# A change to a kernel

A Trainium2 kernel in raw Bass for eight cores. Each change is traced through the code before it is run; then its result is given, and at the end why.

## The inputs

From the reference program:

~~~python
D_MODEL = 1024
BATCH = 1
SEQ = 2048
DEPTH = 1
HEAD_DIM = 64
W_A = D_MODEL // 4
W_B = D_MODEL // 2
W_C = D_MODEL // 4
NH_A = W_A // HEAD_DIM
NH_B = W_B // HEAD_DIM
NG_C = 4
G_C = W_C // NG_C
N_HEADS_TOTAL = NH_A + NH_B + W_C // HEAD_DIM
MIX_WIDTH = W_A + W_B + W_C
IN_COLS = 2 * W_A + 3 * W_B + W_C
CHUNK = 128
SB_BLOCK = 128
POOL_WINDOWS = (2, 4, 8, 16)
D_FF = ((8 * D_MODEL // 3) + 127) // 128 * 128
CONV_WIDTH = 3
EPS = 1e-6
kernel_name = "hybrid_sgu_stickbreak_pool_convffn"
_drawn_inputs = setup_inputs
def setup_inputs(seed: int = 0) -> dict:
    key = jax.random.key(seed)
    ks = jax.random.split(key, 16)
    f32 = jnp.float32
    def nrm(k, shape, scale):
        return jax.random.normal(k, shape, f32) * scale
    return {
        "x": nrm(ks[0], (BATCH, SEQ, D_MODEL), 1.0),
        "norm1_g": 1.0 + nrm(ks[1], (DEPTH, D_MODEL), 0.05),
        "w_in": nrm(ks[2], (DEPTH, D_MODEL, IN_COLS), D_MODEL ** -0.5),
        "sgu_norm_g": 1.0 + nrm(ks[3], (DEPTH, W_A), 0.05),
        "sgu_w": nrm(ks[4], (DEPTH, NH_A, CHUNK, CHUNK), 0.05),
        "sgu_b": 1.0 + nrm(ks[5], (DEPTH, NH_A, CHUNK), 0.05),
        "pool_w": nrm(ks[6], (DEPTH, NG_C, G_C, G_C), G_C ** -0.5),
        "pool_scale": 1.0 + nrm(ks[7], (DEPTH, W_C), 0.05),
        "mix_norm_g": 1.0 + nrm(ks[8], (DEPTH, MIX_WIDTH), 0.05),
        "w_o": nrm(ks[9], (DEPTH, MIX_WIDTH, D_MODEL), MIX_WIDTH ** -0.5),
        "norm2_g": 1.0 + nrm(ks[10], (DEPTH, D_MODEL), 0.05),
        "w_up": nrm(ks[11], (DEPTH, D_MODEL, 2 * D_FF), D_MODEL ** -0.5),
        "conv_w": nrm(ks[12], (DEPTH, CONV_WIDTH, 2 * D_FF), CONV_WIDTH ** -0.5),
        "conv_b": nrm(ks[13], (DEPTH, 2 * D_FF), 0.01),
        "w_down": nrm(ks[14], (DEPTH, D_FF, D_MODEL), D_FF ** -0.5),
        "final_g": 1.0 + nrm(ks[15], (D_MODEL,), 0.05),
    }
def setup_inputs(seed=0):
    import zlib
    import numpy as np
    out = dict(_drawn_inputs(seed))
    spreads = {}
    factors = {'sgu_norm_g': 8.0, 'sgu_b': 7.794, 'pool_scale': 3.039, 'conv_b': 8.0}
    for name, (base, spread) in spreads.items():
        noise = np.random.default_rng([zlib.crc32(name.encode()), seed]).standard_normal(out[name].shape)
        drawn = base * np.exp(spread * noise) if base else spread * noise
        out[name] = __import__('jax').numpy.asarray(drawn.astype(out[name].dtype))
    for name, factor in factors.items():
        out[name] = (out[name] * factor).astype(out[name].dtype)
    return out
~~~

## The kernel

This version passes the check below. Parts that the changes do not touch are left out, as marked.

~~~python
from contextlib import ExitStack
import concourse.bass as bass
from concourse import mybir
F32 = mybir.dt.float32
F32R = mybir.dt.float32r
BF16 = mybir.dt.bfloat16
ACT = mybir.ActivationFunctionType
ALU = mybir.AluOpType
AX_X = mybir.AxisListType.X
P = 128
NCORES = 8
S, D = 2048, 1024
KD = D // P
# ... lines 14 to 21 left out
NT = S // TW
# ... lines 23 to 38 left out
FIRST = [min(n for n, u in enumerate(UNITS) if u[0] == T) for T in range(NT)]
LAST = [max(n for n, u in enumerate(UNITS) if u[0] == T) for T in range(NT)]
# ... lines 41 to 45 left out
X_OWN, X_PREV = NT + 1, NT
SQ_TILES = (X_OWN, NT - 1, X_PREV)
EXTRAS = [("p", 0), ("p", 1), ("u", 0), ("u", 1), ("v", 0), ("v", 1)]
NUP = 4
W_Q, W_UP, W_CTX, W_K, W_V, W_END = 0, 8, 16, 20, 28, 36
# ... lines 51 to 61 left out
XQ = 4
KQ = KD // XQ
# ... lines 64 to 68 left out
def k_job(J):
    T, part = NT - 1 - J // 4, J % 4
    return (T, 2 * (J // 4) + part) if part < 2 else None
def v_job(J):
    T, part = NT - 1 - J // 4, J % 4
    return (T, part - 2, 2 * (J // 4) + part - 2) if part >= 2 else None
def half_jobs(n):
    T, s = step_in_tile(n)
    if T is None:
# ... lines 78 to 80 left out
def x_quarters(n):
    T, s = step_in_tile(n)
    if T is None or T < 2:
        return []
    q = s - (1 if T >= HALF else 2)
    return [(T - 2, q)] if 0 <= q < XQ else []
def place_of(X):
    return {X_OWN: 0, NT - 1: 1, X_PREV: 2}.get(X, X_OWN - X)
def job_before(n):
    for J, half in half_jobs(n - 1):
        if half:
            return J
    return None
def sums_of(r):
    return [i for i, (unit, _) in enumerate(SUMS) if unit == r]
def sums_before(n):
    return len([i for i, (unit, _) in enumerate(SUMS) if unit < n])
def sum_index(T, h):
    return next(i for i, (r, head) in enumerate(SUMS) if UNITS[r][0] == T and head == h)
def unit_index(T, h):
    return next(n for n, (tile, heads) in enumerate(UNITS) if tile == T and (h in heads or heads == h))
def x_step(n):
    T, s = step_in_tile(n)
    return (T - 2, s) if T is not None and T >= 2 else (None, None)
# ... lines 105 to 125 left out
def split_products(pe, out, parts, first=True, last=True):
    n = len(parts)
    for i, (sh, sl, mh, ml) in enumerate(parts):
# ... lines 129 to 178 left out
    at = dict(zip((n for n, _, _ in attention), starts(a0, attention)))
# ... lines 180 to 254 left out
def build(nc, io):
    m = memory(nc)
    with ExitStack() as ctx:
# ... lines 258 to 274 left out
        stat_done, mean_done, pow_done, spread_done, bc_done, rbc_done, own_done = (
            sem(n) for n in ("stat_done", "mean_done", "pow_done", "spread_done", "bc_done", "rbc_done", "own_done"))
# ... lines 277 to 281 left out
        scores_done, keep_done, gate_done, carry_in, scan_done, carried, weighted, here_ready = (
            sem(n) for n in ("scores_done", "keep_done", "gate_done", "carry_in", "scan_done", "carried", "weighted", "here_ready"))
# ... lines 284 to 290 left out
        sguw_ready, window_step, window_mean, pooled_done = sem("sguw_ready"), sem("window_step"), sem("window_mean"), sem("pooled_done")
# ... lines 292 to 319 left out
        def x_squares(X):
            return m["xo_sq"] if X == X_OWN else m["xp_sq"] if X == X_PREV else m["xk_sq"]
        def quarter(X, q):
            return XQ * place_of(X) + q
        def x_own(part, k):
            return two((m["xo_hi"] if part == 0 else m["xo_lo"])[:, k, :])[:, :, PADW:PW]
        def v_tokens(c, k):
# ... lines 327 to 330 left out
            return x_high(X_PREV)[:, k, cols], x_low(X_PREV)[:, k, cols]
# ... lines 332 to 335 left out
        def w_home(w, part):
# ... lines 337 to 341 left out
            if w < W_K:
                return m["wc_" + name][:, 2 * (w - W_CTX):2 * (w - W_CTX) + 2]
            return (m["wk_" + name] if w < W_V else m["wv_" + name])[:, (w - W_K) % KD]
# ... lines 345 to 401 left out
        def _(sp):
            def load_x(X, q):
                i = quarter(X, q)
                if i >= 2:
                    sp.wait_ge(xhi_done, i - 1)
                    sp.wait_ge(xlo_done, i - 1)
                    sp.wait_ge(xsq_done, min(i - 1, len(SQ_TILES) * XQ))
                src = io["x_first"][q] if X == X_OWN else io["x_prev"][q] if X == X_PREV else io["x_tiles"][X, q]
                sp.dma_start(m["x_raw"][:, q % 2, 0:KQ * x_width(X)], src).then_inc(xr_loaded[q % 2], 16)
# ... lines 411 to 419 left out
            def move_k(J):
                T, e = k_job(J)
                sp.wait_ge(k_split, e + 1)
                if T + 2 < NT:
                    sp.wait_ge(scores_done, LAST[T + 2] + 1)
                if T == NT - 1:
                    sp.wait_ge(q_done, 1)
                for odd in range(2):
                    for a in range(2):
                        dst = k_t[T % 2][a * HD:(a + 1) * HD, 4 * (J % 4):4 * (J % 4) + 4, :]
                        dst = dst.rearrange("p (j o) t -> p j o t", o=2)[:, :, odd].bitcast(F32)
                        src = m["k_tmp"][odd * HD:(odd + 1) * HD, a].rearrange("p (j t) -> p j t", j=2)
                        sp.dma_start(dst, src).then_inc(k_moved, 16)
            sp.dma_start(m["g1"][:], io["g1"]).then_inc(g_loaded, 16)
            for q in range(XQ):
                load_x(X_OWN, q)
                load_w(2 * q)
                load_w(2 * q + 1)
            for w in range(W_UP, W_CTX):
                load_w(w)
            for half in range(2):
                load_x(NT - 1, 2 * half)
                load_x(NT - 1, 2 * half + 1)
                load_w(W_CTX + 2 * half)
                load_w(W_CTX + 2 * half + 1)
            sp.dma_start(m["inv_count"][:], io["inv_count"]).then_inc(count_loaded, 16)
            for w in range(W_K, W_K + 4):
                load_w(w)
            sp.wait_ge(q_split, 2)
            for odd in range(2):
                rs, other = slice(odd * HD, (odd + 1) * HD), slice((1 - odd) * HD, (2 - odd) * HD)
                src, dst = (m["q_t"][some].rearrange("p (j o) a t -> p o j (a t)", o=2)[:, odd].bitcast(F32) for some in (rs, other))
                sp.dma_start(dst, src).then_inc(q_moved, 16)
            sp.dma_start(m["query_at"][:], io["query_at"]).then_inc(at_loaded, 16)
            for w in range(W_K + 4, W_V):
                load_w(w)
            for half in range(2):
                load_x(X_PREV, 2 * half)
                load_x(X_PREV, 2 * half + 1)
                load_w(W_V + 2 * half)
# ... lines 460 to 471 stand in the diff
            sp.dma_start(m["sgu_g"][:], io["sgu_g"].to_broadcast([P, 256])).then_inc(sgug_loaded, 16)
            for n, src in (("g2", "g2"), ("g_mix", "g_mix"), ("g_final", "g_final"), ("conv", "conv"), ("pool_scale", "pool_scale")):
                sp.dma_start(m[n][:], io[src]).then_inc(gains_loaded, 16)
            load_x(NT - 3, 0)
            load_x(NT - 3, 1)
            load_tokens(NT - 2, 1)
            load_tokens(NT - 3, 0)
            for n in range(FIRST[0] + 3):
                X, s = x_step(n)
                if s in (0, 1) and X < NT - 3:
                    load_x(X, s)
                for Y, q in x_quarters(n - 1):
                    if q < 2:
                        load_x(Y, q + 2)
                J = job_before(n)
                if J is not None and k_job(J):
                    move_k(J)
                if s == 1:
                    load_tokens(X, 1)
                if s == 4 and X > 0:
                    load_tokens(X - 1, 0)
                if n == 1:
                    sp.wait_ge(taken, len(EXTRAS) + 2)
                    sp.dma_start(m["pool_w"][:], io["pool_w"]).then_inc(pw_loaded, 16)
                if n == FIRST[1] + 1:
                    sp.wait_ge(xlo_done, XQ * (X_OWN + 1))
# ... lines 498 to 548 left out
        def _(pool):
# ... lines 550 to 564 left out
            def low_x(X, q):
                pool.wait_ge(xhi_done, quarter(X, q) + 1)
                w = x_width(X)
                ks = slice(q * KQ, (q + 1) * KQ)
                pool.tensor_tensor(x_low(X)[:, ks, 0:w], x_raw(X, q), x_high(X)[:, ks, 0:w].bitcast(F32), ALU.subtract).then_inc(xlo_done, 1)
# ... lines 570 to 575 left out
            def fold_last():
                sq = m["xo_sq"]
                pool.wait_ge(sq_folded, XQ - 1)
                pool.tensor_tensor(sq[:, 0], sq[:, 0], sq[:, 1], ALU.add).then_inc(sq_folded, 1)
            def inverse_rms(X):
                pool.wait_ge(mean_done, place_of(X) + 1)
                if X == X_OWN:
                    pool.tensor_tensor(m["front_stat"][:, 1], m["front_stat"][:, 0], m["minus_half"][0:FRONT, 0:NBLK], ALU.pow)
                pool.tensor_tensor(m["rcol"][:, rcols(X)], m["meansq"][:, rcols(X)], m["minus_half"][:, 0:2], ALU.pow).then_inc(pow_done, 1)
            def low_k(J):
                _, e = k_job(J)
                pool.wait_ge(k_high, e + 1)
                low = m["k_tmp"][:, 1]
                pool.tensor_tensor(low.bitcast(F32R), low, m["k_tmp"][:, 0], ALU.subtract).then_inc(k_split, 1)
            def bring_carry(n):
                if n == 0:
                    pool.wait_ge(carry_ready, 1)
                    pool.wait_ge(w_split, W_END)
# ... lines 594 to 597 left out
                    pool.wait_ge(weighted, n - RING + 1)
                pool.tensor_copy(carry_col(n), carry_of(n)).then_inc(carry_in, 1)
            def weigh(n):
                r, w = rows(n), parts(n)
                pool.wait_ge(scan_done, n + 1)
                pool.tensor_copy(carry_of(n), m["keep"][0:r, n % RING, 0:w, 0]).then_inc(carried, 1)
                if weighed_in_bank(n):
                    return
                pool.wait_ge(gate_done, n + 1)
                pool.wait_ge(carry_in, n + 1)
                g = m["gate"][0:r, n % RING, 0:w]
                pool.tensor_tensor(g, m["keep"][0:r, n % RING, 0:w, 1:TW + 1], g, ALU.mult).then_inc(weighted, 1)
            tok, p = m["p_t"], FIRSTW
            sum2, sum4, window = m["sum2"], m["sum4"], m["window"]
            sum8 = sum2[:, 0]
            lo, hi = slice(0, HD), slice(HD, P)
            def own_cols(ap, back):
                return two(ap)[:, :, PADW - back:PW - back]
            window_steps = [
                (sum2[:, :, 1:p], tok[:, :, 1:p], tok[:, :, 0:p - 1]),
                (two(window[lo, 0]), own_cols(tok[lo, 0], 0), own_cols(tok[lo, 0], 1)),
                (two(window[hi, 0]), own_cols(sum2[hi, 0], 0), own_cols(sum2[hi, 0], 2)),
                (sum4[:, 3:p], sum2[:, 1, 3:p], sum2[:, 1, 1:p - 2]),
                (two(window[lo, 1]), own_cols(sum4[lo, :], 0), own_cols(sum4[lo, :], 4)),
# ... lines 622 to 635 stand in the diff
                pool.wait_ge(window_mean, 1)
                for j in range(2):
                    pool.tensor_tensor(own_cols(tok[:, j], 0), two(window[:, j]), own_cols(tok[:, j], 0), ALU.subtract).then_inc(pooled_done, 1)
            def clear_pads():
                pool.wait_ge(job_done, 4 * (NT - 1))
                pool.memset(m["v_pad"][:], 0.0).then_inc(pads_zero, 1)
            def inverse_heads(g):
                cols, w = group_cols(g), 2 * len(GROUPS[g])
                pool.wait_ge(head_mean, 3 * g + 3)
                for b in range(BPT):
                    pool.tensor_tensor(m["y_stat"][:, 1, b, cols], m["y_stat"][:, 0, b, cols], m["minus_half"][:, 0:w], ALU.pow).then_inc(head_pow, 1)
                pool.tensor_tensor(m["y_stat_halo"][:, 1, :, cols], m["y_stat_halo"][:, 0, :, cols], m["minus_half"][0:HALO, 0:NBLK * w].rearrange("p (b c) -> p b c", b=NBLK), ALU.pow).then_inc(head_pow, 1)
            pool.memset(m["q_halo"][:].bitcast(F32), 0.0).then_inc(q_halo_zero, 1)
            for q in range(XQ):
                low_x(X_OWN, q)
                if q:
                    fold_own(q)
            fold_last()
            inverse_rms(X_OWN)
# ... lines 655 to 671 stand in the diff
                    low_k(J)
                if n < NU:
                    weigh(n)
                if n + 2 < NU:
                    bring_carry(n + 2)
                X, s = x_step(n)
                for Y, q in x_quarters(n):
                    low_x(Y, q)
                if X is not None and s == mean_step(X):
# ... lines 681 to 690 stand in the diff
                    clear_pads()
                if n == FIRST[1] + 2:
                    pool.wait_ge(mix_loaded, 32)
                    pool.affine_select(out=m["sgu_w"][:], in_=m["sgu_w"][:], compare_op=ALU.is_ge, fill=0.0, base=0,
                                       pattern=[[0, 4], [1, P]], channel_multiplier=-1).then_inc(sguw_ready, 1)
            def low_o(dc):
                pool.wait_ge(wo_high, dc + 1)
                pool.tensor_tensor(wo_lo[dc % WORING][:], m["wo_raw"][:, dc % 2].rearrange("p (k d) -> p k d", k=KD),
                                   wo_hi[dc % WORING][:].bitcast(F32), ALU.subtract).then_inc(wo_split_pool, 1)
            for g in range(len(GROUPS)):
                inverse_heads(g)
            for dc in POOL_WO:
                low_o(dc)
            def sum_squares(dc, squared, summed, cols):
                pool.wait_ge(squared, dc + 1)
                sq, total = m["x2_sq"][:, dc % SQRING, cols], m["x2_sum"][:, cols]
                if dc == 0:
                    pool.tensor_copy(total, sq).then_inc(summed, 1)
                else:
                    pool.wait_ge(summed, dc)
                    pool.tensor_tensor(total, total, sq, ALU.add).then_inc(summed, 1)
            def low_up(i):
                pool.wait_ge(wu_high, i + 1)
                pool.tensor_tensor(m["up_lo"][:, i % 4], up_raw(i).rearrange("p (k f) -> p k f", k=KD),
# ... lines 715 to 731 left out
        def _(act):
            def high_w(w):
                act.wait_ge(w_loaded[w % WRING], 16 * (w // WRING + 1))
                if w == W_CTX:
                    act.wait_ge(q_done, 1)
                if w == W_K:
                    act.wait_ge(extra_done, NUP)
                if w == W_V:
                    act.wait_ge(extra_done, NUP + 1)
                if W_CTX <= w < W_K:
                    raw = m["w_raw"][:, w % WRING].rearrange("p (a n) -> p a n", a=2)
                    for a in range(2):
                        k = 2 * (w - W_CTX) + a
                        high = act.activation(w_home(w, 0)[:, a], raw[:, a], ACT.Copy, scale=m["g1"][:, k:k + 1])
                    high.then_inc(w_high, 1)
                else:
                    k = w % KD if w < W_CTX else (w - W_K) % KD
                    act.activation(w_home(w, 0), m["w_raw"][:, w % WRING], ACT.Copy, scale=m["g1"][:, k:k + 1]).then_inc(w_high, 1)
# ... lines 750 to 769 left out
            def keep_rms(X):
                act.wait_ge(bc_done, X_OWN - X)
                if X < NT - 2:
                    act.wait_ge(k32_done, 2 * (NT - 2 - X))
                act.activation(m["rstd_bc"][:, X % 2], misc[:, 256:512], ACT.Copy).then_inc(rbc_done, 1)
            def high_k(J):
                _, e = k_job(J)
                act.wait_ge(k32_done, e + 1)
                act.activation(m["k_tmp"][:, 0].bitcast(F32R), m["k_tmp"][:, 1], ACT.Copy).then_inc(k_high, 1)
            def high_v(J):
                T, b, e = v_job(J)
                act.wait_ge(job_done, J + 1)
                act.wait_ge(pow_done, place_of(T) + 1)
                if T == NT - 2:
                    act.wait_ge(v_summed, 1)
                if T + 2 < NT:
                    act.wait_ge(av_done, sums_before(FIRST[T + 1]))
                act.activation(v_t[T % 2][:, b, :, 0, :], job_bank(J)[:].rearrange("p (h e) -> p h e", h=NHB), ACT.Copy,
                               scale=m["rcol"][:, 2 * T + b:2 * T + b + 1]).then_inc(v_high, 1)
            def gates(n):
                r, w = rows(n), parts(n)
                act.wait_ge(scores_done, n + 1)
                if n == 0:
                    act.wait_ge(w_split, W_END)
# ... lines 794 to 822 left out
                act.activation(m["q_t"][rs].rearrange("p (j o) a t -> p o j a t", o=2)[:, odd, :, 0], m["q_tmp"][rs], ACT.Copy).then_inc(q_high, 1)
            act.wait_ge(const_ready, 1)
            act.activation(m["front_stat"][:, 0], ones[0:FRONT, 0:NBLK], ACT.Copy).then_inc(table_ready, 1)
            act.wait_ge(g_loaded, 16)
            for q in range(XQ):
                high_x(X_OWN, q)
                high_w(2 * q)
                high_w(2 * q + 1)
                square_x(X_OWN, q)
            for w in range(W_UP, W_CTX):
                high_w(w)
            for q in range(2):
                high_x(NT - 1, q)
                square_x(NT - 1, q)
            high_w(W_CTX)
            high_w(W_CTX + 1)
            keep_own()
            for q in range(2, XQ):
                high_x(NT - 1, q)
                square_x(NT - 1, q)
            high_w(W_CTX + 2)
            high_w(W_CTX + 3)
            high_q(0)
# ... lines 846 to 863 stand in the diff
            act.wait_ge(taken, len(EXTRAS) + 2)
            act.activation(m["u"][:], m["u"][:], ACT.Gelu).then_inc(u_gelu, 1)
            act.activation(m["v"][:], m["v"][:], ACT.Gelu).then_inc(v_gelu, 1)
            act.wait_ge(v_gelu, 1)
            act.activation(m["v_sq"][:], m["v"][:], ACT.Square).then_inc(v_squared, 1)
            square_tokens(NT - 2, 0)
            def copy_b(j):
                act.wait_ge(yb_done, j + 1)
                act.activation(m["y_t"][:, 2 + j], proj[j % 2][:, 0:TOK], ACT.Copy).then_inc(yb_copied, 1)
            def scale_c():
                act.wait_ge(gains_loaded, 80)
                for j in range(2):
                    act.wait_ge(pool_done, j + 1)
                    act.activation(m["y_t"][:, 6 + j], proj[j][:, 0:TOK], ACT.Copy, scale=m["pool_scale"][:, j:j + 1]).then_inc(yc_done, 1)
            def square_y(q):
                c = ORDER[2 * q]
                if q >= 2:
                    act.wait_ge(head_sums, q - 1)
                act.activation(m["y_sq"][:, q % 2], m["y_t"][:, c:c + 2], ACT.Square).then_inc(ysq_done, 1)
            def high_o(dc):
                act.wait_ge(wo_loaded[dc % 2], 16 * (dc // 2 + 1))
                if dc == 2:
                    act.wait_ge(sgu_done, 2)
                if dc >= WORING:
                    act.wait_ge(wo_done, dc - WORING + 1)
                act.activation(wo_hi[dc % WORING][:], m["wo_raw"][:, dc % 2].rearrange("p (k d) -> p k d", k=KD), ACT.Copy).then_inc(wo_high, 1)
            def high_y(at):
                c = ORDER[at]
# ... lines 892 to 908 stand in the diff
                if TURN_LAG <= n < NU + TURN_LAG:
                    high_att(n - TURN_LAG)
                for Y, q in x_quarters(n):
                    high_x(Y, q)
                for b in range(BPT):
                    if X is not None and s == square_step(X, b):
                        square_tokens(X, b)
                if n == 0:
                    square_tokens(NT - 2, 1)
                for Y in range(NT - 2):
                    if n == turn_step(Y):
                        keep_rms(Y)
                if step == 5:
                    scale_c()
                if step == 6:
                    act.wait_ge(yc_done, 2)
                    square_y(0)
                if step == 7:
                    act.wait_ge(ya_done, 2)
                    square_y(1)
                if step in (6, 7):
                    high_o(step - 6)
                if step == 10:
# ... lines 932 to 945 left out
            def high_up(i):
# ... lines 947 to 949 left out
                elif i >= 2:
# ... lines 951 to 988 left out
            for i in range(2 * NF):
# ... lines 990 to 993 left out
                elif f:
# ... lines 995 to 1013 left out
        def _(dve):
            def low_w(w):
                dve.wait_ge(w_high, w + 1)
                if W_CTX <= w < W_K:
                    raw = m["w_raw"][:, w % WRING].rearrange("p (a n) -> p a n", a=2)
                    for a in range(2):
                        k = 2 * (w - W_CTX) + a
                        low = dve.scalar_tensor_tensor(out=w_home(w, 1)[:, a], in0=raw[:, a], scalar=m["g1"][:, k:k + 1], in1=w_home(w, 0)[:, a].bitcast(F32),
                                                       op0=ALU.mult, op1=ALU.subtract)
                    low.then_inc(w_split, 1)
                else:
                    k = w % KD if w < W_CTX else (w - W_K) % KD
                    dve.scalar_tensor_tensor(out=w_home(w, 1), in0=m["w_raw"][:, w % WRING], scalar=m["g1"][:, k:k + 1], in1=w_home(w, 0).bitcast(F32),
                                             op0=ALU.mult, op1=ALU.subtract).then_inc(w_split, 1)
            def fold_squares(X):
                sq, base = x_squares(X), XQ * place_of(X)
                dve.wait_ge(xsq_done, base + XQ)
                for q in range(1, XQ):
# ... lines 1032 to 1034 left out
                dve.wait_ge(sq_folded, base + XQ - 1)
# ... lines 1036 to 1045 left out
            def spread_rms(X):
                dve.wait_ge(pow_done, place_of(X) + 1)
# ... lines 1048 to 1052 left out
            def scale_k(J):
                T, e = k_job(J)
                dve.wait_ge(job_done, J + 1)
                dve.wait_ge(rbc_done, NT - T)
                if e:
                    dve.wait_ge(k_moved, 64 * e)
                dve.tensor_tensor(m["k_tmp"][:, 1].rearrange("p (j t) -> p j t", j=2), proj[J % 2][:].rearrange("p (j t) -> p j t", j=2),
                                  m["rstd_bc"][:, T % 2].unsqueeze(1).to_broadcast([P, 2, TW]), ALU.mult).then_inc(k32_done, 1)
            def low_v(J):
                T, b, e = v_job(J)
                dve.wait_ge(v_high, e + 1)
                dve.scalar_tensor_tensor(out=v_t[T % 2][:, b, :, 1, :], in0=job_bank(J)[:].rearrange("p (h e) -> p h e", h=NHB),
                                         scalar=m["rcol"][:, 2 * T + b:2 * T + b + 1], in1=v_t[T % 2][:, b, :, 0, :].bitcast(F32),
                                         op0=ALU.mult, op1=ALU.subtract).then_inc(v_split, 1)
# ... lines 1067 to 1129 left out
            def take(kind, j):
                out = extra_bank[kind, j]
                dve.wait_ge(extra_done, EXTRAS.index((kind, j)) + 1)
                if kind == "u":
                    dve.tensor_tensor(two(m["u"][:, j]), two(out[:, 0:TOK]), two(m["rstd_own"][:])[:, :, PADW:PW], ALU.mult).then_inc(taken, 1)
                elif kind == "p":
                    dve.tensor_tensor(m["p_t"][:, j], out[:, 0:FIRSTW], m["rstd_own"][:], ALU.mult).then_inc(taken, 1)
                else:
                    X = X_OWN if j == 0 else X_PREV
                    dve.wait_ge(pow_done, place_of(X) + 1)
                    for b in range(2):
                        dve.tensor_scalar(m["v"][:, 2 * j + b], out[:, b * 256:(b + 1) * 256], m["rcol"][:, 2 * X + b:2 * X + b + 1], None, ALU.mult).then_inc(taken, 1)
            def scale_q(j):
                dve.wait_ge(own_done, 1)
                dve.wait_ge(q_done, 1)
                dve.scalar_tensor_tensor(out=two(m["q_tmp"][:, j]), in0=two(z_banks[j][:, 0:TOK]), scalar=QSCALE, in1=two(m["rstd_own"][:])[:, :, PADW:PW],
                                         op0=ALU.mult, op1=ALU.mult).then_inc(q32_done, 1)
            def low_q(odd):
                dve.wait_ge(q_high, odd + 1)
                rs = slice(odd * HD, (odd + 1) * HD)
                q = m["q_t"][rs].rearrange("p (j o) a t -> p o j a t", o=2)[:, odd]
                dve.tensor_tensor(q[:, :, 1], m["q_tmp"][rs], q[:, :, 0].bitcast(F32), ALU.subtract).then_inc(q_split, 1)
            for w in range(W_Q, W_UP + 6):
                low_w(w)
            mean_rms(X_OWN)
            low_w(W_UP + 6)
            low_w(W_UP + 7)
            spread_rms(X_OWN)
            low_w(W_CTX)
            low_w(W_CTX + 1)
            dve.wait_ge(own_done, 1)
            take("p", 0)
            take("p", 1)
            for j in range(4):
                scale_q(j)
            take("u", 0)
            low_w(W_CTX + 2)
# ... lines 1167 to 1183 stand in the diff
                rs = slice(half * HD, (half + 1) * HD)
                for e in range(2):
                    dve.tensor_copy(m["comb"][rs, e, e * HD:(e + 1) * HD], ident[rs, rs]).then_inc(comb_ready, 1)
            dve.wait_ge(q_halo_zero, 1)
            dve.wait_ge(q_moved, 32)
            for a in range(2):
                dst = m["q_halo"][:].rearrange("p (h x) -> p h x", h=NHB)[:, :, a * HALO_ROWS:a * HALO_ROWS + NHALO].rearrange("p h (b t) -> p h b t", b=NBLK)
# ... lines 1191 to 1206 stand in the diff
            def square_means_v():
                dve.wait_ge(v_squared, 1)
                dve.tensor_reduce(m["v_stat"][:, 0], m["v_sq"][:].rearrange("p b (h e) -> p (b h) e", h=4), AX_X, ALU.add).then_inc(v_summed, 1)
                dve.wait_ge(v_summed, 1)
                dve.tensor_scalar(m["v_stat"][:, 1], m["v_stat"][:, 0], 1.0 / HD, EPS, ALU.mult, ALU.add).then_inc(v_mean, 1)
            def norm_v():
                dve.wait_ge(v_pow, 1)
                dve.tensor_tensor(vh, vh, m["v_stat"][:, 2].unsqueeze(2).to_broadcast([P, 16, HD]), ALU.mult).then_inc(v_normed, 1)
            def gain_v():
                dve.wait_ge(sgug_loaded, 16)
                dve.wait_ge(v_normed, 1)
                dve.tensor_tensor(m["v"][:], m["v"][:], m["sgu_g"][:].unsqueeze(1).to_broadcast([P, 4, 256]), ALU.mult).then_inc(v_scaled, 1)
            def head_means(g):
                cols = group_cols(g)
                dve.wait_ge(head_sums, GROUPS[g].stop // 2)
                for b in range(BPT):
                    dve.tensor_scalar(m["y_stat"][:, 0, b, cols], misc[:, 16 * b + cols.start:16 * b + cols.stop], 1.0 / HD, EPS, ALU.mult, ALU.add).then_inc(head_mean, 1)
                dve.tensor_scalar(m["y_stat_halo"][:, 0, :, cols], misc[0:HALO, 32:64].rearrange("p (b c) -> p b c", b=NBLK)[:, :, cols], 1.0 / HD, EPS, ALU.mult, ALU.add).then_inc(head_mean, 1)
            def spread_heads(g):
                cols, w = group_cols(g), 2 * len(GROUPS[g])
                dve.wait_ge(head_pow, 3 * g + 3)
                if g:
                    dve.wait_ge(head_bc, GROUPS[g].start)
                for b in range(BPT):
# ... lines 1231 to 1236 left out
            def low_y(at):
                c = ORDER[at]
                dve.wait_ge(y_high, at + 1)
                dve.scalar_tensor_tensor(out=m["y_lo"][:, c], in0=m["y_t"][:, c], scalar=m["g_mix"][:, c:c + 1], in1=m["y_hi"][:, c].bitcast(F32),
                                         op0=ALU.mult, op1=ALU.subtract).then_inc(y_split, 1)
            def gate_a(j):
                dve.wait_ge(sgu_done, j + 1)
                if j:
                    dve.wait_ge(ya_done, j)
                dve.wait_ge(mix_loaded, 32)
                dve.tensor_tensor(m["s_b"][:], proj[j][:, 0:TOK], m["sgu_b"][:, j], ALU.add).then_inc(sb_done, 1)
                dve.wait_ge(sb_done, j + 1)
                dve.wait_ge(u_gelu, 1)
                dve.tensor_tensor(m["y_t"][:, j], m["s_b"][:], m["u"][:, j], ALU.mult).then_inc(ya_done, 1)
            def low_o(dc):
                dve.wait_ge(wo_high, dc + 1)
                dve.tensor_tensor(wo_lo[dc % WORING][:], m["wo_raw"][:, dc % 2].rearrange("p (k d) -> p k d", k=KD),
                                  wo_hi[dc % WORING][:].bitcast(F32), ALU.subtract).then_inc(wo_split, 1)
            for n in range(NU + AV_LAG):
                if n == AV_LAG:
                    dve.wait_ge(pooled_done, 2)
                T, s = step_in_tile(n)
                X, _ = x_step(n)
# ... lines 1260 to 1265 stand in the diff
                    scan(n)
                    if weighed_in_bank(n):
# ... lines 1268 to 1279 stand in the diff
                    add_y(sums[1])
                folded = n - AV_LAG - 1
                if 0 <= folded < NU and UNITS[folded][0] == HALF and UNITS[folded][1]:
                    fold_y(UNITS[folded][1])
                if n == 0:
                    square_means_v()
                if n == 2:
                    norm_v()
                if n == 3:
                    gain_v()
                if n == 0:
                    mean_tokens(NT - 2)
                if X is not None and s == mean_step(X):
                    mean_tokens(X)
                if X is not None and s == mean_step(X) + 1:
                    spread_rms(X)
                step = last_step(n)
                if step == 6:
                    gate_a(0)
                    gate_a(1)
                if step in (7, 8):
                    head_means(step - 7)
                if step in (7, 9):
# ... lines 1303 to 1391 left out
            for i in range(2 * NF):
# ... lines 1393 to 1395 left out
                elif i:
# ... lines 1397 to 1420 left out
        def _(pe):
            def free_proj(J):
                if k_job(J - 2):
                    pe.wait_ge(k32_done, k_job(J - 2)[1] + 1)
                else:
                    pe.wait_ge(v_split, v_job(J - 2)[2] + 1)
            def project(J, half, start=0, stop=KD):
                T = NT - 1 - J // 4
                xh, xl = x_high(T), x_low(T)
                if half == start == 0:
                    free_proj(J)
                    pe.wait_ge(xlo_done, XQ * (place_of(T) + 1))
                if k_job(J):
# ... lines 1434 to 1437 left out
                else:
                    b, kh = J % 4 - 2, KD // 2
                    ts = slice(b * P, (b + 1) * P)
                    if T == NT - 1:
                        pe.wait_ge(w_split, W_V + (half + 1) * kh)
# ... lines 1443 to 1447 left out
            def sum_x(X):
                i = SQ_TILES.index(X)
                if i:
                    pe.wait_ge(mean_done, i)
                    pe.wait_ge(own_done, 1)
                pe.wait_ge(sq_folded, XQ * (i + 1))
                sq = x_squares(X)
                groups = [(slice(2 * b, 2 * b + 2), P, b * P) for b in range(BPT)]
                if X == X_OWN:
                    groups = [(slice(2 * b, 2 * b + 2), P, b * PW + FRONT) for b in range(NBLK)]
                    groups += [(slice(4 + 2 * b, 6 + 2 * b), FRONT, b * PW) for b in range(NBLK)]
                for cols, w, t0 in groups:
                    mm = pe.matmul(misc[0:w, cols], sq[:, 0, t0:t0 + w], ones[:], start=True, stop=True)
                mm.then_inc(stat_done, 1)
# ... lines 1462 to 1541 left out
            sum_x(X_OWN)
            def project_up(kind, j, k):
                col = (2 * (kind == "p") + j) * P
                w = (m["wup_hi"][:, k, col:col + P], m["wup_lo"][:, k, col:col + P])
                out = extra_bank[kind, j]
                if kind == "p":
                    return split_products(pe, out[:, 0:FIRSTW], [(*w, m["xo_hi"][:, k], m["xo_lo"][:, k])], first=k == 0, last=k == KD - 1)
                return split_products(pe, two(out[:, 0:TOK]), [(*w, x_own(0, k), x_own(1, k))], first=k == 0, last=k == KD - 1)
            for k in range(KD):
                pe.wait_ge(w_split, W_UP + k + 1)
                for kind, j in EXTRAS[:3]:
                    mm = project_up(kind, j, k)
                    if k == KD - 1:
                        mm.then_inc(extra_done, 1)
                if k == 5:
                    turn_own()
            pe.wait_ge(q32_done, 1)
            for k in range(KD):
                mm = project_up("u", 1, k)
            mm.then_inc(extra_done, 1)
            def project_context(j):
                pe.wait_ge(q32_done, 2 + j)
                out = extra_bank["v", j]
                for k in range(KD):
# ... lines 1566 to 1573 stand in the diff
                mm.then_inc(extra_done, 1)
            project_context(0)
            xh, xl = x_high(NT - 1), x_low(NT - 1)
            def project_first(ks, pairs):
                for k in ks:
                    pe.wait_ge(w_split, W_K + k + 1)
                    pe.wait_ge(xlo_done, XQ + k // KQ + 1)
                    for j in pairs:
                        if k == 0 and j % 2 == 0:
                            pe.wait_ge(taken, j // 2 + 1)
                        cs = slice(j * P, (j + 1) * P)
                        mm = split_products(pe, job_bank(j // 2)[:, j % 2 * TW:(j % 2 + 1) * TW],
                                            [(m["wk_hi"][:, k, cs], m["wk_lo"][:, k, cs], xh[:, k], xl[:, k])],
# ... lines 1587 to 1600 stand in the diff
                pe.wait_ge(pw_loaded, 16)
                pe.wait_ge(v_split, 2 * NT)
                for j in range(2):
                    pe.matmul(two(proj[j][:, 0:TOK]), m["pool_w"][:, j], two(m["p_t"][:, j])[:, :, PADW:PW], start=True, stop=True).then_inc(pool_done, 1)
            def gate_products():
                pe.wait_ge(vp_loaded, 128)
                pe.wait_ge(sguw_ready, 1)
                for j in range(2):
                    pe.wait_ge(yc_done, j + 1)
                    for b in range(NBLK):
                        for chunk, cols, ts in ((NBLK + b, slice(b * BW, b * BW + HALO), slice(P - HALO, P)), (b, slice(b * BW + HALO, (b + 1) * BW), slice(0, P))):
                            for e in range(2):
                                mm = pe.matmul(proj[j][:, cols], m["v_pad"][:, chunk, 2 * j + e], m["sgu_w"][:, 2 * j + e, ts], start=e == 0, stop=e == 1)
                    mm.then_inc(sgu_done, 1)
            def join_heads(j):
                pe.wait_ge(y_added, sum_index(0, 2 * j + 1) + 1)
                if j < 2:
                    pe.wait_ge(ya_done, j + 1)
                else:
                    pe.wait_ge(yb_copied, j - 1)
                if j == 0:
                    pe.wait_ge(comb_ready, 4)
                for e in range(2):
                    mm = pe.matmul(proj[j % 2][:, 0:TOK], m["comb"][:, e], m["y_sb"][:, 2 * j + e], start=e == 0, stop=e == 1)
                mm.then_inc(yb_done, 1)
            def sum_heads(q):
# ... lines 1627 to 1631 left out
                for i in range(2):
                    for b, w in enumerate(BLOCK_ROWS):
# ... lines 1634 to 1636 left out
            def turn_heads(g):
# ... lines 1638 to 1642 left out
                for at in GROUPS[g]:
# ... lines 1644 to 1650 left out
                    for b, w in enumerate(BLOCK_ROWS):
# ... lines 1652 to 1741 left out
            def up(i):
# ... lines 1743 to 1749 left out
                elif i < 4:
# ... lines 1751 to 1764 left out
            for b, w in enumerate(BLOCK_ROWS):
# ... lines 1766 to 1788 left out
def laid_out(inputs):
# ... lines 1790 to 1821 left out
    shared["x_tiles"] = xt.reshape(P, XQ, KQ, NT, TW).transpose(3, 1, 0, 2, 4).reshape(NT, XQ, P, KQ * TW)
# ... lines 1823 to 1827 left out
    for c in range(NCORES):
# ... lines 1829 to 1831 left out
        def by_quarter(t):
            return t.reshape(P, XQ, -1).transpose(1, 0, 2)
        before = np.maximum(np.concatenate([np.arange(b - HALO, b + P) for b in begin]).astype(np.float32) + 1, 1)
        at = np.full((P, 2, NT), -1.0, np.float32)
# ... lines 1836 to 1858 left out
~~~

## The check

Each version is built for the chip and then run in the instruction-level simulator with its race detector on. The run must end, and the outputs must be finite and agree with the reference within bounds. A version can fail by a data race, a semaphore race, a deadlock, NaN or inf, wrong values, a read of memory that it has not written, or a refusal by the build. The simulator fills memory that was never written with NaN and refuses most reads of bytes that still belong to an earlier tile.

## Change 1, to the kernel above

~~~diff
--- before.py
+++ after.py
@@ -460,12 +460,12 @@
                 load_w(W_V + 2 * half + 1)
             load_w(W_V + 4)
             load_w(W_V + 5)
+            load_x(NT - 2, 0)
+            load_x(NT - 2, 1)
             move_k(0)
             load_w(W_V + 6)
+            move_k(1)
             load_w(W_V + 7)
-            load_x(NT - 2, 0)
-            load_x(NT - 2, 1)
-            move_k(1)
             load_x(NT - 2, 2)
             load_x(NT - 2, 3)
             load_tokens(NT - 2, 0)
@@ -622,14 +622,15 @@
                 (sum8[hi, 7:p], sum4[hi, 7:p], sum4[hi, 3:p - 4]),
                 (two(window[hi, 1]), own_cols(sum8[hi], 0), own_cols(sum8[hi], 8)),
             ]
-            def add_windows():
-                for n, (out, a, b) in enumerate(window_steps):
+            def add_windows(steps):
+                for n in steps:
+                    out, a, b = window_steps[n]
                     if n:
                         pool.wait_ge(window_step, n)
                     else:
                         pool.wait_ge(taken, 2)
                     pool.tensor_tensor(out, a, b, ALU.add).then_inc(window_step, 1)
-                pool.wait_ge(window_step, len(window_steps))
+                pool.wait_ge(window_step, steps.stop)
             def subtract_token():
                 pool.wait_ge(count_loaded, 16)
                 pool.tensor_tensor(window[:], window[:], m["inv_count"][:], ALU.mult).then_inc(window_mean, 1)
@@ -655,17 +656,17 @@
             for q in range(XQ):
                 low_x(NT - 1, q)
             inverse_rms(NT - 1)
-            low_x(X_PREV, 0)
-            low_x(X_PREV, 1)
+            for q in range(XQ):
+                low_x(X_PREV, q)
             low_k(0)
-            low_x(X_PREV, 2)
-            low_x(X_PREV, 3)
+            low_k(1)
             inverse_rms(X_PREV)
-            low_k(1)
-            for q in range(XQ):
-                low_x(NT - 2, q)
+            low_x(NT - 2, 0)
+            low_x(NT - 2, 1)
             bring_carry(0)
             bring_carry(1)
+            low_x(NT - 2, 2)
+            low_x(NT - 2, 3)
             for n in range(NU + AV_LAG):
                 J = job_before(n)
                 if J is not None and k_job(J):
@@ -681,10 +682,14 @@
                     inverse_rms(X)
                 if n == 0:
                     inverse_rms(NT - 2)
-                    add_windows()
-                if n == 1:
+                    add_windows(range(0, 3))
+                if n == 2:
+                    pool.wait_ge(pow_done, place_of(NT - 3) + 1)
+                    add_windows(range(5, 7))
+                if n == 3:
                     subtract_token()
                 if n == 1:
+                    add_windows(range(3, 5))
                     pool.wait_ge(v_mean, 1)
                     pool.tensor_tensor(m["v_stat"][:, 2], m["v_stat"][:, 1], m["minus_half"][:, 0:16], ALU.pow).then_inc(v_pow, 1)
                 if n == FIRST[1] + 3:
@@ -846,18 +851,23 @@
             high_q(1)
             for w in range(W_K, W_K + 4):
                 high_w(w)
-            keep_rms(NT - 1)
             for w in range(W_K + 4, W_V):
                 high_w(w)
             for q in range(XQ):
                 high_x(X_PREV, q)
                 square_x(X_PREV, q)
+            high_w(W_V)
+            high_w(W_V + 1)
+            keep_rms(NT - 1)
+            high_w(W_V + 2)
             high_k(0)
-            for w in range(W_V, W_END):
+            high_w(W_V + 3)
+            high_w(W_V + 4)
+            high_k(1)
+            for w in range(W_V + 5, W_END):
                 high_w(w)
             high_x(NT - 2, 0)
             high_x(NT - 2, 1)
-            high_k(1)
             high_x(NT - 2, 2)
             high_x(NT - 2, 3)
             high_v(2)
@@ -892,17 +902,16 @@
                 act.wait_ge(y_normed, at + 1)
                 act.activation(m["y_hi"][:, c], m["y_t"][:, c], ACT.Copy, scale=m["g_mix"][:, c:c + 1]).then_inc(y_high, 1)
             for n in range(NU + AV_LAG):
+                J = job_before(n)
+                if J is not None and v_job(J):
+                    high_v(J)
                 if n < NU:
                     gates(n)
                 X, s = x_step(n)
                 if n == 2:
                     keep_rms(NT - 2)
-                J = job_before(n)
-                if J is not None:
-                    if k_job(J):
-                        high_k(J)
-                    else:
-                        high_v(J)
+                if J is not None and k_job(J):
+                    high_k(J)
                 step = last_step(n)
                 if step in (9, 10):
                     copy_b(step - 9)
@@ -1167,17 +1176,17 @@
             low_w(W_CTX + 3)
             low_q(0)
             low_q(1)
+            take("u", 1)
+            for w in range(W_K, W_K + 4):
+                low_w(w)
             fold_squares(NT - 1)
-            take("u", 1)
-            low_w(W_K)
-            low_w(W_K + 1)
+            take("v", 0)
+            low_w(W_K + 4)
+            low_w(W_K + 5)
             mean_rms(NT - 1)
-            low_w(W_K + 2)
+            low_w(W_K + 6)
             spread_rms(NT - 1)
-            low_w(W_K + 3)
-            take("v", 0)
-            for w in range(W_K + 4, W_V):
-                low_w(w)
+            low_w(W_K + 7)
             dve.wait_ge(const_ready, 5)
             dve.wait_ge(const_zero, 3)
             for half in range(2):
@@ -1191,16 +1200,16 @@
                 src = m["q_t"][:, :, a].rearrange("p h (b t) -> p h b t", b=NBLK)[:, :, :, 0:HALO]
                 dve.tensor_copy(dst, src.bitcast(F32)).then_inc(q_halo_ready, 1)
             mark_queries(NT - 1)
+            low_w(W_V)
             scale_k(0)
+            low_w(W_V + 1)
+            scale_k(1)
+            low_w(W_V + 2)
+            low_w(W_V + 3)
             fold_squares(X_PREV)
-            for w in range(W_V, W_V + 4):
+            for w in range(W_V + 4, W_END):
                 low_w(w)
             mean_rms(X_PREV)
-            low_w(W_V + 4)
-            low_w(W_V + 5)
-            scale_k(1)
-            low_w(W_V + 6)
-            low_w(W_V + 7)
             take("v", 1)
             low_v(2)
             vh = m["v"][:].rearrange("p b (h e) -> p (b h) e", h=4)
@@ -1260,6 +1269,12 @@
                 if n == 1:
                     spread_rms(NT - 2)
                 sums = sums_of(n - AV_LAG) if n >= AV_LAG else []
+                J = job_before(n)
+                if J is not None:
+                    if k_job(J):
+                        scale_k(J)
+                    else:
+                        low_v(J)
                 if sums:
                     add_y(sums[0])
                 if n < NU:
@@ -1268,12 +1283,6 @@
                         weigh(n)
                     if n == LAST[T] and T:
                         mark_queries(T - 1)
-                J = job_before(n)
-                if J is not None:
-                    if k_job(J):
-                        scale_k(J)
-                    else:
-                        low_v(J)
                 if TURN_LAG <= n < NU + TURN_LAG:
                     low_att(n - TURN_LAG)
                 if len(sums) > 1:
@@ -1566,8 +1575,6 @@
                     pe.wait_ge(w_split, W_CTX + k // 2 + 1)
                     if j:
                         pe.wait_ge(xlo_done, 2 * XQ + k // KQ + 1)
-                    elif k == 5:
-                        sum_x(NT - 1)
                     for b in range(2):
                         mm = split_products(pe, out[:, b * 256:(b + 1) * 256], [(*v_tokens(2 * j + b, k), m["wc_hi"][:, k], m["wc_lo"][:, k])],
                                             first=k == b == 0, last=k == KD - 1 and b == 1)
@@ -1587,14 +1594,15 @@
                                             first=k == j % 2 == 0, last=k == KD - 1 and j % 2 == 1)
                         if k == KD - 1 and j % 2:
                             mm.then_inc(job_done, 1)
-            project_first(range(0, 3), range(0, 4))
+            project_first(range(0, 4), range(0, 4))
+            sum_x(NT - 1)
+            project_first(range(4, KD), range(0, 2))
+            project_first(range(4, 6), range(2, 4))
             turn_rms(NT - 1)
-            project_first(range(3, 4), range(0, 4))
-            project_first(range(4, KD), range(0, 2))
-            project_first(range(4, KD), range(2, 4))
-            sum_x(X_PREV)
+            project_first(range(6, KD), range(2, 4))
             project_context(1)
             project(2, 0)
+            sum_x(X_PREV)
             project(2, 1)
             def pool_products():
                 pe.wait_ge(pooled_done, 2)
~~~

### Trace

1. Hunks in order.
 - SP: `load_x(NT - 2, 0/1)` goes ahead of `move_k(0)`, and `move_k(1)` ahead of `load_w(W_V + 7)` (x_raw, w_raw, k_tmp, k_moved).
 - Pool helper: `add_windows(steps)` takes a range (sum2, sum4, window, window_step).
 - Pool prologue: all X_PREV lows precede `low_k(0)` and `low_k(1)`; the NT-2 lows surround the carries.
 - Pool loop: windows are split over n = 0, 1, 2 and subtraction moves to n = 3, with a new pow_done wait.
 - ACT prologue: `keep_rms(NT - 1)`, `high_k(0)` and `high_k(1)` are placed among the W_V weights.
 - ACT loop: high_v precedes `gates(n)`.
 - DVE prologue: folds, takes, weights and scale_k are reordered.
 - DVE loop: scale_k/low_v precede add_y and scan.
 - PE: `sum_x(NT - 1)` leaves project_context(0) and goes between project_first parts; `turn_rms` is later; `sum_x(X_PREV)` follows `project(2, 0)`.

2. SP x loads. Can `load_x(NT - 2, 1)` block `move_k(0)` for ever? place_of(NT-2) = 3, so i = 12 and 13. The second waits xhi_done 12, xlo_done 12 and xsq_done 12. ACT does all of `high_x(X_PREV, q)` and `square_x(X_PREV, q)` before `high_k(0)`. Pool does `low_x(X_PREV, q)` for four q before `low_k(0)`. None of them needs move_k(0), so the loads proceed. Had Pool kept `low_k(0)` before quarter 2 there would be a cycle, but the hunk moves both sides.

3. scale_k(1) and the weight ring. scale_k(1) has e = 1 and waits `k_moved` 64, from move_k(0)'s four DMAs of 16. Before move_k(0), SP has loaded W_V..W_V+5. The load_w body and WRING are left out. If the ring has four slots, W_V+4 needs low_w(W_V), which DVE does before scale_k(0), and W_V+5 needs low_w(W_V+1), between scale_k(0) and scale_k(1). W_V+6 needs low_w(W_V+2), after scale_k(1), but it is loaded after move_k(0). W_V+7 needs low_w(W_V+3), also independent of move_k(1). That closes for four slots or more; fewer cannot be excluded from the printed lines.

4. scale_k(0). It waits job_done 1 and rbc_done 1. `keep_rms(NT - 1)` follows high_w(W_V+1), whose data SP loads with no dependence on scale_k(0) under the same ring. keep_rms needs bc_done 2 from turn_rms(NT-1). PE reaches it after range(4, KD) pairs 0..1, needing w_split W_K+8. DVE does low_w(W_K+7) right after `spread_rms(NT - 1)`, before scale_k(0). spread needs pow_done 2, pow needs mean_done 2, mean needs stat_done 2 from sum_x(NT-1), which PE issues after k = 0..3. DVE splits W_K..W_K+3 before folding. No cycle.

5. scale_k(1) also waits job_done 2, from `project_first(range(6, KD), range(2, 4))`, after turn_rms. ACT reaches high_k(1) after high_w(W_V+4), already loaded. Pool low_k(1) then waits k_high 2. k_tmp[:, 1] is rewritten only after k_moved 64. The reuse is closed.

6. misc bank. Can PE's `sum_x(X_PREV)` write misc while ACT's keep_rms reads `misc[:, 256:512]`? The Trainium skill's PSUM page makes any two-engine access to one bank and quadrant a collision. sum_x(X_PREV) waits sq_folded 12. Those folds are DVE's `fold_squares(X_PREV)`, issued after scale_k(0), which waited rbc_done 1. So the read has ended. For sum_x(NT-1), `pe.wait_ge(own_done, 1)` and mean_done 1 cover the own tile's readers, and turn_rms(NT-1) follows mean_rms through pow and spread_rms.

7. Does sum_x(X_PREV) starve anyone? PE's project(2, 0) waits w_split W_V+4; DVE does that split before fold_squares(X_PREV). project_context(1) needs xlo_done 12, available by step 2. mean_rms(X_PREV) comes after W_END splits, and SP has loaded W_V+7 before `load_x(NT - 2, 2)`, which waits xlo_done 13. That low follows inverse_rms(X_PREV), after mean_done 3. Chain closed.

8. Removed implications. extra_done 5 formerly implied sum_x(NT-1) was issued; high_w(W_V) waits on it. Now it does not. But high_w(W_V) follows high_x(X_PREV, 2), whose load (i = 10) waits xlo_done 9. That low is issued after `inverse_rms(NT - 1)`, which waits mean_done 2, hence stat_done 2. The order survives another way. ACT's writes for X_PREV quarters 0 and 1 no longer follow keep_rms(NT-1); whether those bytes overlay xk_sq depends on memory(), left out, and the names are separate.

9. Windows. Trips: n = 0 runs 0, 1, 2; n = 1 runs 3, 4; n = 2 runs 5, 6. Step k waits window_step k, and the tail waits 3, 5, 7, so each RAW is ordered. Step 5 overwrites sum2[:, 0] on the high half, last read by step 2; window_step 5 covers it. Seven entries are covered. The n = 3 subtraction follows all of them, although its text stands before the n == 1 block.

10. The new `pool.wait_ge(pow_done, place_of(NT - 3) + 1)` wants 5. Sources: own, NT-1, X_PREV, NT-2 (n = 0), NT-3. The last is Pool's own `inverse_rms(X)` at `s == mean_step(X)`, above this block in the same trip. It holds if mean_step(NT-3) falls at n ≤ 2, and is a self-wait for ever otherwise. mean_step is left out. The printed lines do not show a failure.

11. DVE waits pooled_done 2 at n == AV_LAG, before that trip's scan. Pool's subtraction at n = 3 follows weigh(3), which waits scan_done 4. With AV_LAG of 3 or less there is a cycle; with 4 or more, scan(3) is already issued. AV_LAG is left out. AV products come after turns at TURN_LAG, so a lag above 3 is plausible but not shown.

12. Loop reorder. At trip n, ACT's high_v now needs only the job finished at n-1, pow_done and av_done for tiles T+2 and above; DVE's low_v waits that. No printed wait in high_v needs scan(n) or add_y(n) directly; the PE loop is left out. scale_k may wait on keep_rms(NT-2), which ACT does at n = 2 after gates(2); bc_done there follows spread_rms(NT-2) from DVE trip 1, so nothing cyclic is printed. v_t overwrites keep their av_done wait.

13. Weighing. The printed waits close the prologue: the riskiest new access is sum_x(X_PREV) into misc, closed by `dve.wait_ge(rbc_done, NT - T)` ahead of the folds. What remains is hang risk from the two hidden constants in steps 10 and 11, with a smaller overlay risk in step 8. The counterpart moves agree on all engines. The forecast is a pass, with deadlock as the main alternative.

Verdict before the run: it passes the check (chance of passing: 68 in 100).

### Result

The version passed the check. It also gave the right result on a Trainium2 chip.

## Why change 1 passed

A near version failed with a data race:

~~~text
RaceCondition: Serialization hazard (Pool instruction with Q7 core 0 reading SBUF partitions 64-79 then Pool instruction with Q7 core 4 reading SBUF partitions 64-79): the earlier instruction is Pool instruction #50 and engine Pool is only synchronized with Pool instructions through #49 when the current instruction issues; two Q7 cores both reading, or both writing, the same 16 SBUF partitions at the same time can corrupt data and hang the Pool engine (seen on trn2 hardware). Make the Pool engine wait for the earlier instruction's completion before it issues the current one.
Earlier instruction:
[cut]
~~~

From that version to this one:

~~~diff
--- before.py
+++ after.py
@@ -631,7 +631,7 @@
                         pool.wait_ge(taken, 2)
                     pool.tensor_tensor(out, a, b, ALU.add).then_inc(window_step, 1)
+                pool.wait_ge(window_step, steps.stop)
             def subtract_token():
                 pool.wait_ge(count_loaded, 16)
-                pool.wait_ge(window_step, len(window_steps))
                 pool.tensor_tensor(window[:], window[:], m["inv_count"][:], ALU.mult).then_inc(window_mean, 1)
                 pool.wait_ge(window_mean, 1)
@@ -685,4 +685,5 @@
                     add_windows(range(0, 3))
                 if n == 2:
+                    pool.wait_ge(pow_done, place_of(NT - 3) + 1)
                     add_windows(range(5, 7))
                 if n == 3:
~~~

The place that could most easily break is the split of the Pool window sums. Steps 2, 5 and 6 work on `hi = slice(HD, P)`, so core 0 serves partitions 64-79. In an instruction starting at partition 0, core 4 serves them. The message states the rule: two cores reading, or both writing, the same 16 partitions need the earlier instruction's completion waited for.

In the passing kernel one call ran all seven steps, chained by `window_step`, and a tail wait followed. Now other Pool work falls between the parts. Leaving a high-half step is protected by `pool.wait_ge(window_step, steps.stop)`: it waits 3 after step 2 and 7 after step 6. Entering step 5 at n == 2 is protected by `pool.wait_ge(pow_done, place_of(NT - 3) + 1)`, a wait for 5 on the increment of `inverse_rms`.

The near version had its tail wait only inside `subtract_token`. Its message reports core 0 then core 4 on 64-79, synchronized only through #49, so a high-half instruction was left unfinished. #50 is likely step 2 or step 6. The restored tail wait prevents that order. The pow_done wait guards the reverse order, core 4 then core 0; no run isolates it.

The trace in hindsight. The pass was foreseen, but its reasons missed the main risk. Step 9 listed the tail waits 3, 5, 7 and closed only data order; step 10 took the pow_done wait solely as a possible hang; step 13 named the misc write as riskiest.

Step 2 is false where it says that keeping `low_k(0)` before quarter 2 would make a cycle. `low_k(0)` waits only for k_high 1, which comes through `scale_k(0)` and `high_k(0)`. Neither of these has a printed wait on `move_k(0)` or on the lows of X_PREV quarters 2 and 3, and as to the lows the loads of those quarters wait only for xlo_done 9 and 10.

Step 12 is false: "needs only the job finished at n-1, pow_done and av_done". For T == NT - 2 the code also has `act.wait_ge(v_summed, 1)`, fed by DVE's `square_means_v()` at n == 0, after low_v's new place.

Steps 3, 8, 10, 11 and 12 rested on left-out lines: ring size, memory overlay, mean_step, AV_LAG and the PE loop. The pass settles the hang doubts and shows no detected overlay fault.

To carry over. When a chain of Pool instructions with different start partitions is split so that other Pool work falls between, check a completion wait on both entering and leaving each part that starts off partition 0.
